# A change to a kernel

A Trainium2 kernel in raw Bass. Each change is traced through the code before it is run; then its result is given, and at the end why.

## The inputs

From the reference program:

~~~python
D_MODEL = 1024
BATCH = 1
SEQ = 512
DEPTH = 2
GRID_W = 64
CTX_LEN = 256
N_MIXERS = 2
N_ATTN_LAYERS = (DEPTH + N_MIXERS - 1) // N_MIXERS
N_GLA_LAYERS = DEPTH // N_MIXERS
RMS_EPS = 1e-6
ATTN_HEAD_DIM = 64
ATTN_HEADS = D_MODEL // ATTN_HEAD_DIM
ATTN_KV_HEADS = 4
ATTN_GROUP = ATTN_HEADS // ATTN_KV_HEADS
WINDOW = 128
ATTN_BLOCK = 128
ATTN_HALO = -(-WINDOW // ATTN_BLOCK) * ATTN_BLOCK
ROPE_THETA = 10000.0
ROPE_AXIS_DIM = ATTN_HEAD_DIM // 2
GLA_HEADS = 4
GLA_KEY_DIM = D_MODEL // 2 // GLA_HEADS
GLA_VAL_DIM = D_MODEL // GLA_HEADS
GLA_GATE_RANK = 16
GLA_GATE_NORM = 16.0
GLA_CHUNK = 64
N_EXPERTS = 16
N_GROUPS = 4
EXPERTS_PER_GROUP = N_EXPERTS // N_GROUPS
TOP_K = 2
D_EXPERT = D_MODEL // 2
MOE_BLOCK = 256
kernel_name = 'hybrid_swa_gla_grouped_moe_dit'
F32 = jnp.float32
_drawn_inputs = setup_inputs
def setup_inputs(seed: int = 0) -> dict:
    key = jax.random.key(seed)
    ks = jax.random.split(key, 23)
    def nrm(k, shape, scale):
        return jax.random.normal(k, shape, F32) * scale
    D = D_MODEL
    qkv_w = ATTN_HEADS * ATTN_HEAD_DIM + 2 * ATTN_KV_HEADS * ATTN_HEAD_DIM
    kd = GLA_HEADS * GLA_KEY_DIM
    vd = GLA_HEADS * GLA_VAL_DIM
    return {
        'x': nrm(ks[0], (BATCH, SEQ, D), 1.0),
        'c': nrm(ks[1], (BATCH, D), 1.0),
        'ctx': nrm(ks[2], (BATCH, CTX_LEN, D), 1.0),
        'c_ctx': nrm(ks[3], (D,), 1.0),
        'ada_w': nrm(ks[4], (DEPTH, D, 6 * D), 0.5 * D ** -0.5),
        'ada_b': nrm(ks[5], (DEPTH, 6 * D), 0.02),
        'norm_mix_g': 1.0 + nrm(ks[6], (DEPTH, D), 0.05),
        'norm_ffn_g': 1.0 + nrm(ks[7], (DEPTH, D), 0.05),
        'final_g': 1.0 + nrm(ks[8], (D,), 0.05),
        'attn_w_qkv': nrm(ks[9], (N_ATTN_LAYERS, D, qkv_w), D ** -0.5),
        'attn_w_o': nrm(ks[10], (N_ATTN_LAYERS, ATTN_HEADS * ATTN_HEAD_DIM, D), (ATTN_HEADS * ATTN_HEAD_DIM) ** -0.5),
        'attn_sinks': nrm(ks[11], (N_ATTN_LAYERS, ATTN_HEADS), 0.5),
        'gla_w_in': nrm(ks[12], (N_GLA_LAYERS, D, 2 * kd + 2 * vd), D ** -0.5),
        'gla_w_a1': nrm(ks[13], (N_GLA_LAYERS, 2, D, GLA_GATE_RANK), D ** -0.5),
        'gla_w_a2': nrm(ks[14], (N_GLA_LAYERS, 2, GLA_GATE_RANK, kd), GLA_GATE_RANK ** -0.5),
        'gla_b_a': nrm(ks[15], (N_GLA_LAYERS, 2, kd), 0.1),
        'gla_norm_g': 1.0 + nrm(ks[16], (N_GLA_LAYERS, GLA_VAL_DIM), 0.05),
        'gla_w_o': nrm(ks[17], (N_GLA_LAYERS, vd, D), vd ** -0.5),
        'router_w': nrm(ks[18], (D, N_EXPERTS), D ** -0.5),
        'router_b': nrm(ks[19], (N_EXPERTS,), 0.01),
        'moe_w_gate': nrm(ks[20], (DEPTH, N_EXPERTS, D, D_EXPERT), D ** -0.5),
        'moe_w_up': nrm(ks[21], (DEPTH, N_EXPERTS, D, D_EXPERT), D ** -0.5),
        'moe_w_down': nrm(ks[22], (DEPTH, N_EXPERTS, D_EXPERT, D), D_EXPERT ** -0.5),
    }
def setup_inputs(seed=0):
    import zlib
    import numpy as np
    out = dict(_drawn_inputs(seed))
    spreads = {}
    factors = {'attn_sinks': 8.0, 'gla_b_a': 3.99, 'gla_norm_g': 3.096}
    for name, (base, spread) in spreads.items():
        noise = np.random.default_rng([zlib.crc32(name.encode()), seed]).standard_normal(out[name].shape)
        drawn = base * np.exp(spread * noise) if base else spread * noise
        out[name] = __import__('jax').numpy.asarray(drawn.astype(out[name].dtype))
    for name, factor in factors.items():
        out[name] = (out[name] * factor).astype(out[name].dtype)
    return out
~~~

## The kernel

This version passes the check below. Parts that the changes do not touch are left out, as marked.

~~~python
from contextlib import ExitStack
import numpy as np
import concourse.bass as bass
from concourse import mybir
from concourse.alu_op_type import AluOpType as ALU
ACT = mybir.ActivationFunctionType
F32 = mybir.dt.float32
I32 = mybir.dt.int32
U32 = mybir.dt.uint32
AX = mybir.AxisListType.X
P = 128
D = 1024
KC = D // P
SEQ, CTX = 512, 256
NL, NX = SEQ // P, CTX // P
NT = NL + NX
GRID_W = 64
EPS = 1e-6
NEG = -1e30
PW = 512
RING = 3
HEADS, HD = 16, 64
HQ = 4
GH, GK, GV = 4, 128, 256
RANK = 16
SUB = 32
NE, NG, EPG = 16, 4, 4
# ... lines 28 to 59 left out
        self.arena, self.at, self.end = arena, at, end
# ... lines 61 to 72 left out
        self.eng, self.sem, self.n, self.base = eng, sem, 0, None
# ... lines 74 to 77 left out
def build(nc, a, out):
    with ExitStack() as ctx:
        sem = lambda name: ctx.enter_context(nc.semaphore(name))
        const_np, coff = constants()
        ncon = const_np.shape[1]
        ARENA = 53100
        arena = ctx.enter_context(nc.sbuf_tensor("arena", [P, ARENA], F32))
        slot_idx = ctx.enter_context(nc.sbuf_tensor("slot_idx", [P, NT * 2], U32))
        table_i = ctx.enter_context(nc.sbuf_tensor("table_i", [P, 32], I32))
        ps = [ctx.enter_context(nc.psum_tensor(f"bank{b}", [P, 512], F32)) for b in range(8)]
        mods = nc.dram_tensor("mods", [2, 2 * 6 * D], F32, kind="Internal").ap()
# ... lines 89 to 92 left out
        X = fixed.take(NT, D)
        rows0 = fixed.at
        rows = fixed.take(6, D)
        hT0 = fixed.at
        hT = fixed.take(KC, NT * P)
# ... lines 98 to 101 left out
        stat = fixed.take(256)
        R0 = fixed.at
        C = lambda k: con[:, coff[k][0]:coff[k][1]]
        ident, ones = C("ident"), C("ones")
        region = lambda at=R0, end=ARENA: Region(arena, at, end)
        ss, ms, rstd = stat[:, 0:32], stat[:, 32:64], stat[:, 64:96]
        r = region()
        hbuf = r.take(2, D)
        junk = r.take(D)
# ... lines 111 to 115 left out
        prob, probT = r.take(2, 640), r.take(2, 640)
# ... lines 117 to 120 left out
        o_tok = region(hT0, R0).take(NT, D)
        oT = qT
        wo_tmp = r.take(512)
        r = region()
        H = r.take(NT, D)
        xg = r.take(D)
        xT = r.take(KC, P)
        sil, hid, hidT, ysb = r.take(DE), r.take(DE), r.take(FC, P), r.take(D)
        comb = r.take(4, D)
        rw = r.take(KC, NE)
        rt = Region(arena, r.at, r.at + 96 * 10 + 200)
        sc, sel, posn, s1, s2, M, t96, t96b, slot = [rt.take(NT, NE) for _ in range(9)]
        gs, gpos, g1, gt = [rt.take(NT, NG) for _ in range(4)]
        c1, c2, slotf = rt.take(NT), rt.take(NT), rt.take(NT, 2)
        r.at = rt.at
# ... lines 136 to 142 stand in the diff
        zq = region(hb_at).take(2, 512)
        a2b = region(hb_at + 1024).take(2, 512)
        ktok, kTg, qTg, Vg, G = r.take(NT, 512), r.take(GH, SEQ), r.take(GH, SEQ), r.take(NT, D), r.take(NL, D)
        xc_at = RING * KC * PW + NL * D
# ... lines 147 to 153 left out
        r3 = region(hb_at, hb_at + 2048)
        qh1, qp = r3.take(SEQ), r3.take(SEQ)
        khat = r3.take(NT, P)
        S_tmp = r3.take(GV)
# ... lines 158 to 165 stand in the diff
        rsg = stat[:, 120:128]
        def ring_panel(slot):
            return ring[:, slot].rearrange("p (k n) -> p k n", k=KC)
        def panel(j):
            return ring_panel(j % RING)
# ... lines 171 to 184 left out
        J_WO0 = ADA + 3
        J_M0 = J_WO0 + 2
        J_GLA = J_M0 + 3
        J_WO1 = J_GLA + 6
        J_M1 = J_WO1 + 2
        consts_loaded, c_loaded, c_silu = sem("consts_loaded"), sem("c_loaded"), sem("c_silu")
        x_in, zeroed, zero_ready = sem("x_in"), sem("zeroed"), sem("zero_ready")
# ... lines 192 to 198 stand in the diff
        qkv_product, z_ready, qkv_turned, qkvT_copied = sem("qkv_product"), sem("z_ready"), sem("qkv_turned"), sem("qkvT_copied")
        scores_done, shift_ready, probs_ready = sem("scores_done"), sem("shift_ready"), sem("probs_ready")
        pa_turned, pb_turned, pa_copied, pb_copied = sem("pa_turned"), sem("pb_turned"), sem("pa_copied"), sem("pb_copied")
        pv_done, sinkarg_ready, sinkexp_ready, o_ready = sem("pv_done"), sem("sinkarg_ready"), sem("sinkexp_ready"), sem("o_ready")
        wo_product, wo_added = [sem("wo_product0"), sem("wo_product1")], [sem("wo_added0"), sem("wo_added1")]
        logits_done, gates_exp, picks_ready, ranks_done = sem("logits_done"), sem("gates_exp"), sem("picks_ready"), sem("ranks_done")
        table_ready, scattered = sem("table_ready"), sem("scattered")
# ... lines 206 to 208 left out
        gathered = [sem("gathered_a"), sem("gathered_b")]
        combined = sem("combined")
        a_product, a_copied, z_product, ln_ready, la_ready = sem("a_product"), sem("a_copied"), sem("z_product"), sem("ln_ready"), sem("la_ready")
        gla_product, gla_evac, gla_turned, glaT_copied, silu_g = sem("gla_product"), sem("gla_evac"), sem("gla_turned"), sem("glaT_copied"), sem("silu_g")
        b_done, b_copied, tails_done, tails_exp = sem("b_done"), sem("b_copied"), sem("tails_done"), sem("tails_exp")
        args_ready, exps_ready, kq_ready, khat_ready = sem("args_ready"), sem("exps_ready"), sem("kq_ready"), sem("khat_ready")
# ... lines 215 to 221 stand in the diff
        MODULE = {"mix0": (0, 0, "norm_mix_g"), "ffn0": (0, 3, "norm_ffn_g"), "mix1": (1, 0, "norm_mix_g"), "ffn1": (1, 3, "norm_ffn_g")}
        ROWSEQ = ["mix0", "ffn0", "mix1", "ffn1", "final"]
        gla_steps = ([(0, t) for t in range(NL)] + [(1, t) for t in range(NT)] + [(n, t) for n in (2, 3) for t in range(NT)]
                     + [(n, t) for n in (4, 5) for t in range(NL)])
        gla_last = [max(m for m, (n, _) in enumerate(gla_steps) if n == k) + 1 for k in range(6)]
        turn_of = {m: i for i, m in enumerate([m for m, (n, t) in enumerate(gla_steps) if n < 2 and t < NL])}
        phases = {}
        def barrier(eng):
            phases[eng.engine] = phases.get(eng.engine, 0) + 1
            eng.drain().then_inc(phase_end, 1)
            eng.wait_ge(phase_end, 4 * phases[eng.engine])
        def wait_panel(eng, j, extra=None):
# ... lines 234 to 237 left out
        def _(sp):
# ... lines 239 to 261 left out
            def experts(l, j0, first_waits, extra):
                s = L[l]
                wg = a["moe_w_gate"][l].rearrange("e (k p) n -> e p k n", p=P)
                wu = a["moe_w_up"][l].rearrange("e (k p) n -> e p k n", p=P)
                wd = a["moe_w_down"][l].rearrange("e (f p) n -> e p f n", p=P)
                for n, w in enumerate((wg, wu, wd)):
                    first_waits[n]()
                    load(j0 + n, w[0], FC if n == 2 else KC)
                sp.wait_ge(table_ready, l + 1)
                nblk = sp.value_load(table_i[0:1, 31:32], min_val=NE, max_val=NE + MAX_EXTRA)
                sp.wait_ge(scattered, 16 * 2 * (NT if l == 0 else NT + NL))
                sp.dma_start(xg, xbuf[0:P, :]).then_inc(s["x_loaded"], 16)
                with sp.Fori(1, nblk) as i:
                    e = sp.value_load(table_i[0:1, bass.ds(i, 1)], min_val=0, max_val=NE - 1)
                    sp.wait_ge(s["x_turned"], i)
                    sp.dma_start(xg, xbuf[bass.ds(i * P, P), :]).then_inc(s["x_loaded"], 16)
                    for n, (w, used) in enumerate(((wg, "gate_done"), (wu, "up_done"), (wd, "down_done"))):
                        sp.wait_ge(s[used], i)
                        src = w[bass.ds(e, 1)].rearrange("o p k n -> (o p) k n")
                        load(j0 + n, src, FC if n == 2 else KC)
# ... lines 282 to 288 stand in the diff
                    sp.wait_ge(L[0][("gate_done", "up_done", "down_done")[n]], n0)
                else:
                    sp.wait_ge(gla_product, gla_last[n - 3])
                load(J_GLA + n, cols(a["gla_w_in"][0], n))
# ... lines 293 to 299 stand in the diff
                sp.dma_start(out[t * P:(t + 1) * P, :], H[:, t]).then_inc(out_stored, 16)
            sp.wait_ge(out_stored, 16 * NL)
        @block.gpsimd
        def _(pool):
# ... lines 304 to 318 left out
                    pool.wait_ge(mods_stored[k], 16 * (js[-1] + 1) // 2)
# ... lines 320 to 356 stand in the diff
                step(nc.gpsimd.tensor_tensor(stat[:, 130:131], C("one"), C("one"), ALU.mult))
                for t in range(T):
                    m = t + (0 if l == 0 else NT)
                    if t >= 2:
                        pool.wait_ge(combined, m - 1)
                    for c in range(2):
                        pool.indirect_dma_start(
# ... lines 364 to 386 stand in the diff
            small(gnrow, a["gla_norm_g"].to_broadcast([P, GV]))
# ... lines 388 to 391 left out
            for n in range(GH * NL):
                pool.wait_ge(og_sq, n + 1)
# ... lines 394 to 439 stand in the diff
                        nc.tensor.matmul(ps[5][:, t * NE:(t + 1) * NE], ones, M[:, t2], start=(t2 == 0), stop=False)
                    nc.tensor.matmul(ps[5][:, t * NE:(t + 1) * NE], C("before"), M[:, t], start=(t == 0), stop=True)
                mm = product(ps[6][:, 0:NE], lambda t: ones, lambda t: M[:, t], T)
                mm.then_inc(ranks_done, 1)
                barrier(pe)
                nblk = pe.value_load(table_i[0:1, 31:32], min_val=NE, max_val=NE + MAX_EXTRA)
                gp, up, dp = panel(j0), panel(j0 + 1), down_panel(j0 + 2)
                def turn_block():
                    for k in range(KC):
                        mm = nc.tensor.transpose(ps[k // 4][:, (k % 4) * P:(k % 4 + 1) * P], xg[:, k * P:(k + 1) * P], ident)
                    mm.then_inc(s["x_turned"], 1)
                pe.wait_ge(s["x_loaded"], 16)
                turn_block()
                with pe.Fori(0, nblk) as i:
                    i16 = i * 16 if extra is None else i * 16 + extra
                    pe.wait_ge(s["xT_act"], i + 1)
                    pe.wait_ge(s["xT_dve"], i + 1)
                    wait_panel(pe, j0, i16)
                    product(ps[2][:], lambda k: xT[:, k, :], lambda k: gp[:, k, :]).then_inc(s["gate_done"], 1)
                    wait_panel(pe, j0 + 1, i16)
                    product(ps[3][:], lambda k: xT[:, k, :], lambda k: up[:, k, :]).then_inc(s["up_done"], 1)
                    pe.wait_ge(s["x_loaded"], i * 16 + 32)
                    turn_block()
                    pe.wait_ge(s["hid_ready"], i + 1)
                    for f in range(FC):
                        mm = nc.tensor.transpose(ps[4][:, f * P:(f + 1) * P], hid[:, f * P:(f + 1) * P], ident)
                    mm.then_inc(s["hid_turned"], 1)
                    pe.wait_ge(s["hidT_ready"], i + 1)
                    wait_panel(pe, j0 + 2, i16)
                    product(ps[5][:], lambda f: hidT[:, f, :], lambda f: dp[:, f, 0:512], FC)
                    product(ps[6][:], lambda f: hidT[:, f, :], lambda f: dp[:, f, 512:1024], FC).then_inc(s["down_done"], 1)
                barrier(pe)
                return nblk
# ... lines 473 to 484 left out
            def ada_fold(j):
# ... lines 486 to 488 left out
                nc.tensor.matmul(ps[6 + j % 2][0:2, :], C("fold"), ada_sum, start=True, stop=True).then_inc(mods_product, 1)
            for j in range(ADA0 + 1):
                if j < ADA0:
                    ada_terms(j)
# ... lines 493 to 499 stand in the diff
                pe.wait_ge(z_ready, m + 1)
# ... lines 501 to 568 left out
            for u in range(U + 2):
# ... lines 570 to 572 left out
                    turn_probs(u - 1)
# ... lines 574 to 587 stand in the diff
                product(ps[2 * d][0:RANK, :], lambda k: wa1[:, k, d * RANK:(d + 1) * RANK], lambda k: hT[:, k, 0:SEQ])
                product(ps[2 * d + 1][0:RANK, 0:CTX], lambda k: wa1[:, k, d * RANK:(d + 1) * RANK],
                        lambda k: hT[:, k, SEQ:SEQ + CTX]).then_inc(a_product, 1)
# ... lines 591 to 619 left out
            for u in range(2 * GH):
# ... lines 621 to 651 left out
                if d == 1:
                    pe.wait_ge(s_masked, u + 1)
                    pe.wait_ge(state_ready, 5 * (u + 1))
                    for t in range(NL):
# ... lines 656 to 660 left out
                        for dd in range(2):
                            nc.tensor.matmul(o, qh[dd][:, t * P:(t + 1) * P], S[dd][:, t, :], start=(dd == 0), stop=False)
# ... lines 663 to 673 stand in the diff
            step = Steps(act, act_steps)
# ... lines 675 to 705 stand in the diff
                    return nc.scalar.copy(xT[:, 0:4, :], ps[0][:].rearrange("p (k n) -> p k n", k=4))
                act.wait_ge(s["x_turned"], 1)
                copy_xT().then_inc(s["xT_act"], 1)
                with act.Fori(0, nblk) as i:
                    act.wait_ge(s["gate_done"], i + 1)
                    nc.scalar.activation(sil, ps[2][:], ACT.Silu).then_inc(s["sil_ready"], 1)
                    act.wait_ge(s["x_turned"], i + 2)
                    copy_xT().then_inc(s["xT_act"], 1)
                    act.wait_ge(s["hid_turned"], i + 1)
                    nc.scalar.copy(hidT.rearrange("p f n -> p (f n)"), ps[4][:]).then_inc(s["hidT_ready"], 1)
                    act.wait_ge(s["down_done"], i + 1)
                    nc.scalar.copy(ysb[:, 0:512], ps[5][:]).then_inc(s["y0_ready"], 1)
                    act.wait_ge(s["y0_ready"], i + 1)
                    act.wait_ge(s["y1_ready"], i + 1)
# ... lines 720 to 725 stand in the diff
                    act.wait_ge(mods_product, j)
                nc.scalar.copy(ada_sum, ps[4 + j % 2][:]).then_inc(ada_copied, 1)
            for j in range(ADA0):
# ... lines 729 to 736 stand in the diff
                copy_ada(ADA0 + m)
                act.wait_ge(qkv_turned, m + 1)
                if n < 2:
                    ins = nc.scalar.copy(qT[:, 4 * n:4 * n + 4, t * P:(t + 1) * P], ps[2 + m % 2][:].rearrange("p (k n) -> p k n", k=4))
# ... lines 741 to 750 left out
            for u in range(U + 1):
# ... lines 752 to 769 left out
                if u >= 1:
# ... lines 771 to 776 left out
                    nc.scalar.copy(probT[:, v % 2, 0:na], ps[4][:, 0:na]).then_inc(pa_copied, 1)
                    if v % HQ == HQ - 1:
                        hh = v // HQ
                        sv = att[:, hh % 2]
# ... lines 781 to 791 stand in the diff
                act.wait_ge(a_product, d + 1)
                nc.scalar.copy(aT[0:RANK, d, 0:SEQ], ps[2 * d][0:RANK, :]).then_inc(a_copied, 1)
                nc.scalar.copy(aT[0:RANK, d, SEQ:SEQ + CTX], ps[2 * d + 1][0:RANK, 0:CTX]).then_inc(a_copied, 1)
# ... lines 795 to 813 left out
            for u in range(2 * GH):
# ... lines 815 to 838 left out
                if d == 1:
                    for t in range(NL):
# ... lines 841 to 843 left out
                            act.wait_ge(og_ready, k - 7)
# ... lines 845 to 854 stand in the diff
            dve.wait_ge(c_silu, 1)
            dve.wait_ge(consts_loaded, 16)
            step(nc.vector.tensor_scalar(csil, csil, 1.0, None, ALU.add))
# ... lines 858 to 862 left out
            def add_bias(j):
# ... lines 864 to 867 left out
                nc.vector.tensor_tensor(ada_out[0:2, j % 2], ps[6 + j % 2][0:2, :], ada_bias[0:2, j % 2], ALU.add).then_inc(mods_added, 1)
            for j in range(ADA0):
# ... lines 870 to 909 stand in the diff
                    step(nc.vector.tensor_tensor(pos[:, :, dl:4], pos[:, :, dl:4], g[:, :, 0:4 - dl], ALU.add))
                    step(nc.vector.tensor_tensor(pos[:, :, 0:4 - dl], pos[:, :, 0:4 - dl], g[:, :, 0:4 - dl], ALU.subtract))
            def route(l):
                T = NT if l == 0 else NL
# ... lines 914 to 972 left out
                for c, s in enumerate((s1, s2)):
                    step(tt(fl(t96), fl(slot), fl(s), ALU.mult))
                    step(nc.vector.tensor_reduce(slotf[:, 0:T, c], t96[:, 0:T], AX, ALU.add))
# ... lines 976 to 978 left out
# ... lines 979 to 986 stand in the diff
                def copy_xT():
                    return nc.vector.tensor_copy(xT[:, 4:8, :], ps[1][:].rearrange("p (k n) -> p k n", k=4))
                dve.wait_ge(s["x_turned"], 1)
                copy_xT().then_inc(s["xT_dve"], 1)
                with dve.Fori(0, nblk) as i:
                    dve.wait_ge(s["sil_ready"], i + 1)
                    dve.wait_ge(s["up_done"], i + 1)
                    nc.vector.tensor_tensor(hid, sil, ps[3][:], ALU.mult).then_inc(s["hid_ready"], 1)
                    dve.wait_ge(s["x_turned"], i + 2)
# ... lines 996 to 1016 stand in the diff
# ... lines 1017 to 1046 left out
            for u in range(U + 2):
# ... lines 1048 to 1078 left out
                if u >= 2 and (u - 2) % HQ == HQ - 1:
# ... lines 1080 to 1090 left out
                    half = HD * (gq % 2)
                    nc.vector.tensor_tensor(o_tok[:, tv, gq * 256:(gq + 1) * 256].rearrange("p (h d) -> p h d", h=HQ),
# ... lines 1093 to 1103 stand in the diff
                t, d = divmod(n, 2)
# ... lines 1105 to 1128 left out
            for u in range(2 * GH):
# ... lines 1130 to 1175 left out
                if d == 1:
                    for t in range(NL):
                        k = h * NL + t
                        dve.wait_ge(og_rstd, k + 1)
                        g = G[:, t, h * GV:(h + 1) * GV]
# ... lines 1181 to 1192 stand in the diff
    import concourse.bacc as bacc
# ... lines 1194 to 1206 left out
~~~

## The check

Each version is built for the chip and then run in the instruction-level simulator with its race detector on. The run must end, and the outputs must be finite and agree with the reference within bounds. A version can fail by a data race, a semaphore race, a deadlock, NaN or inf, wrong values, a read of memory that it has not written, or a refusal by the build. The simulator fills memory that was never written with NaN and refuses most reads of bytes that still belong to an earlier tile. The race detector takes semaphore waits and drains, with what follows from them, as order. Queue order serves between TensorE's matmuls and transposes, except in the row-tile case below; on another engine it does not order a compute instruction's write after an earlier compute instruction's read, whatever the distance. It also counts as data races, when nothing orders them, two engines on one PSUM bank and 32-partition quadrant, reads included; two matmuls from different row tiles of one tiling mode into one bank and quadrant; and two Pool instructions in which different Q7 cores both read or both write the same 16 partitions, the cores being counted from each operand's start partition. A wait on an engine's compute instruction covers its earlier compute instructions. Most reads of SBUF or PSUM bytes last written under another tensor's name are refused, padding included.

## Change 1, to the kernel above

~~~diff
--- before.py
+++ after.py
@@ -136,7 +136,6 @@
         cnt, ext, incl, t16, ovb, tab = [r.take(NE) for _ in range(5)] + [r.take(32)]
         big = r.take(MAX_EXTRA, NE)
         rbrow = r.take(NE)
-        junk2 = comb[:, 0]
         r = region()
         hb_at = r.at
         r.take(2, D)
@@ -158,8 +157,11 @@
         r4 = Region(arena, xc_at, xc_at + 2048)
         S = [r4.take(NL, GV) for _ in range(2)]
         qh, scT = [qh0, qh1], [scT0, scT1]
-        r5 = region(hT0, R0)
+        r5 = region(R0 + 9216, R0 + 15360)
         oTg, grow1, wo_tmp1 = r5.take(KC, SEQ), r5.take(D), r5.take(512)
+        gain = arena[:, R0:R0 + D]
+        junks = {"mix0": junk, "mix1": junk, "ffn0": probT.rearrange("p a b -> p (a b)")[:, 0:D],
+                 "ffn1": arena[:, R0 + 5120:R0 + 5120 + D], "final": xg}
         dec = stat[:, 96:104]
         ssg = stat[:, 104:112]
         msg = stat[:, 112:120]
@@ -192,7 +194,8 @@
         panel_loaded = [sem(f"panel_loaded{s}") for s in range(RING)]
         ada_partial, ada_copied, mods_product, mods_added = sem("ada_partial"), sem("ada_copied"), sem("mods_product"), sem("mods_added")
         mods_stored, bias_loaded = [sem("mods_stored0"), sem("mods_stored1")], [sem("bias_loaded0"), sem("bias_loaded1")]
-        rows_loaded, rows_ready, small_loaded = sem("rows_loaded"), sem("rows_ready"), sem("small_loaded")
+        rows_loaded, gates_loaded, small_loaded = sem("rows_loaded"), sem("gates_loaded"), sem("small_loaded")
+        grow_loaded = sem("grow_loaded")
         phase_end = sem("phase_end")
         sumsq_ready, rstd_ready, normed, h_turned, hT_copied = sem("sumsq_ready"), sem("rstd_ready"), sem("normed"), sem("h_turned"), sem("hT_copied")
         act_steps, dve_steps, pool_steps = sem("act_steps"), sem("dve_steps"), sem("pool_steps")
@@ -215,7 +218,7 @@
         s_done, s_masked, p_done, state_ready, og_done = sem("s_done"), sem("s_masked"), sem("p_done"), sem("state_ready"), sem("og_done")
         og_sq, og_rstd, og_ready = sem("og_sq"), sem("og_rstd"), sem("og_ready")
         out_stored, ones_row = sem("out_stored"), sem("ones_row")
-        SMALL = {"sinks": 16, "router": (48, 144), "gla": 96, "grow1": 112}
+        SMALL = {"sinks": 16, "router": (48, 128), "gla": 96}
         NORM = {"mix0": (list(range(NT)), 0), "ffn0": (list(range(NT)), 6), "mix1": (list(range(NT)), 12),
                 "ffn1": (list(range(NL)), 18), "final": (list(range(NL)), 22)}
         TURN = {"mix0": 0, "wo0": 6, "ffn0": 12, "mix1": 18, "wo1": 24, "ffn1": 28}
@@ -282,7 +285,7 @@
                 sp.wait_ge(s["x_turned"], nblk)
                 sp.dma_start(xg, xbuf[bass.ds(nblk * P, P), :]).then_inc(s["x_loaded"], 16)
                 return nblk
-            n0 = experts(0, J_M0, [lambda: sp.wait_ge(qkv_product, 3 * NT), lambda: sp.wait_ge(wo_product[0], NT),
+            n0 = experts(0, J_M0, [lambda: sp.wait_ge(qkv_product, 3 * NT), lambda: sp.wait_ge(wo_product[0], 2 * NT),
                                    lambda: sp.wait_ge(wo_product[0], 2 * NT)], None)
             for n in range(6):
                 if n < 3:
@@ -293,7 +296,7 @@
             for n in range(2):
                 sp.wait_ge(gla_product, gla_last[3 + n])
                 load(J_WO1 + n, cols(a["gla_w_o"][0], n))
-            experts(1, J_M1, [lambda: sp.wait_ge(gla_product, gla_last[5]), lambda: sp.wait_ge(wo_product[1], NL),
+            experts(1, J_M1, [lambda: sp.wait_ge(gla_product, gla_last[5]), lambda: sp.wait_ge(wo_product[1], 2 * NL),
                               lambda: sp.wait_ge(wo_product[1], 2 * NL)], n0)
             for t in range(NL):
                 sp.wait_ge(normed, NORM["final"][1] + t + 1)
@@ -320,37 +323,47 @@
             load_bias(0)
             load_bias(1)
             store_mods(range(ADA0))
-            def row_loads(name, gates):
-                l, part, gain = MODULE[name]
+            def row_loads(name):
+                l, part, gain_in = MODULE[name]
                 for stream in range(2):
                     for n, q in enumerate((part + 1, part)):
                         src = mods[stream:stream + 1, (l * 6 + q) * D:(l * 6 + q + 1) * D]
                         pool.dma_start(rows[:, 2 * stream + n], src.to_broadcast([P, D])).then_inc(rows_loaded, 16)
-                gr = a[gain][l:l + 1, :].to_broadcast([P, D])
-                pool.dma_start(arena[:, hT0:hT0 + D], gr).then_inc(rows_loaded, 16)
-                if gates:
-                    for stream in range(2):
-                        src = mods[stream:stream + 1, (l * 6 + part + 2) * D:(l * 6 + part + 3) * D]
-                        pool.dma_start(rows[:, 4 + stream], src.to_broadcast([P, D])).then_inc(rows_loaded, 16)
-            def rstds(name):
-                tiles, q0 = NORM[name]
-                for q in range(q0, q0 + len(tiles)):
-                    pool.wait_ge(sumsq_ready, q + 1)
-                    step(nc.gpsimd.tensor_scalar(ms[:, q:q + 1], ss[:, q:q + 1], 1.0 / D, EPS, ALU.mult, ALU.add))
-                    nc.gpsimd.tensor_tensor(rstd[:, q:q + 1], ms[:, q:q + 1], C("neghalf"), ALU.pow).then_inc(rstd_ready, 1)
+                pool.dma_start(gain, a[gain_in][l:l + 1, :].to_broadcast([P, D])).then_inc(rows_loaded, 16)
+            def gate_loads(name):
+                l, part, _ = MODULE[name]
+                for stream in range(2):
+                    src = mods[stream:stream + 1, (l * 6 + part + 2) * D:(l * 6 + part + 3) * D]
+                    pool.dma_start(rows[:, 4 + stream], src.to_broadcast([P, D])).then_inc(gates_loaded, 16)
+            def rstd_tile(name, t):
+                q = NORM[name][1] + t
+                pool.wait_ge(sumsq_ready, q + 1)
+                step(nc.gpsimd.tensor_scalar(ms[:, q:q + 1], ss[:, q:q + 1], 1.0 / D, EPS, ALU.mult, ALU.add))
+                nc.gpsimd.tensor_tensor(rstd[:, q:q + 1], ms[:, q:q + 1], C("neghalf"), ALU.pow).then_inc(rstd_ready, 1)
             def small(dst, src):
                 pool.dma_start(dst, src).then_inc(small_loaded, 16)
             def experts(l):
                 T = NT if l == 0 else NL
+                pool.wait_ge(h_turned, TURN[f"wo{l}"] + T)
                 small(rw, a["router_w"].rearrange("(k p) e -> p k e", p=P))
                 small(rbrow, a["router_b"].unsqueeze(0).to_broadcast([P, NE]))
-                rstds(f"ffn{l}")
+                for t in range(T):
+                    rstd_tile(f"ffn{l}", t)
+                pool.wait_ge(wo_added[l], 2 * T)
+                gate_loads(f"ffn{l}")
                 pool.wait_ge(table_ready, l + 1)
                 for t in range(T):
                     for c in range(2):
                         pool.indirect_dma_start(
                             out=xbuf[:, :], out_offset=bass.IndirectOffsetOnAxis(ap=slot_idx[:, 2 * t + c:2 * t + c + 1], axis=0),
                             in_=H[:, t], in_offset=None).then_inc(scattered, 16)
+                barrier(pool)
+                nxt = "mix1" if l == 0 else "final"
+                pool.wait_ge(scattered, 16 * 2 * (NT if l == 0 else NT + NL))
+                if l == 0:
+                    row_loads("mix1")
+                else:
+                    pool.dma_start(rows[:, 0], a["final_g"].unsqueeze(0).to_broadcast([P, D])).then_inc(rows_loaded, 16)
                 barrier(pool)
                 nblk = pool.value_load(table_i[0:1, 31:32], min_val=NE, max_val=NE + MAX_EXTRA)
                 pool.wait_ge(L[l]["y_stored"], nblk * 16)
@@ -364,23 +377,25 @@
                             out=comb[:, 2 * (t % 2) + c], out_offset=None, in_=ybuf[:, :],
                             in_offset=bass.IndirectOffsetOnAxis(ap=slot_idx[:, 2 * t + c:2 * t + c + 1], axis=0)
                         ).then_inc(gathered[t % 2], 16)
-                barrier(pool)
+                    if t >= 2:
+                        rstd_tile(nxt, t - 2)
+                rstd_tile(nxt, T - 2)
+                rstd_tile(nxt, T - 1)
             barrier(pool)
-            row_loads("mix0", True)
+            row_loads("mix0")
+            gate_loads("mix0")
             step(nc.gpsimd.memset(kT, 0.0))
-            rstds("mix0")
+            for t in range(NT):
+                rstd_tile("mix0", t)
             barrier(pool)
             store_mods(range(ADA0, ADA))
             nc.gpsimd.memset(rows[:, 0], 0.0).then_inc(zero_ready, 1)
             small(sinkrow[:, 0:HEADS], a["attn_sinks"].to_broadcast([P, HEADS]))
             barrier(pool)
             barrier(pool)
-            barrier(pool)
             pool.wait_ge(zeroed, 16 * 2)
-            row_loads("ffn0", True)
+            row_loads("ffn0")
             experts(0)
-            row_loads("mix1", False)
-            rstds("mix1")
             barrier(pool)
             small(wa1, a["wa1"])
             small(a2b[0:RANK + 1], a["a2b"])
@@ -394,46 +409,51 @@
                 step(nc.gpsimd.tensor_scalar(msg[:, n % 8:n % 8 + 1], ssg[:, n % 8:n % 8 + 1], 1.0 / GV, EPS, ALU.mult, ALU.add))
                 nc.gpsimd.tensor_tensor(rsg[:, n % 8:n % 8 + 1], msg[:, n % 8:n % 8 + 1], C("neghalf"), ALU.pow).then_inc(og_rstd, 1)
             barrier(pool)
-            small(grow1, mods[0:1, (6 + 2) * D:(6 + 3) * D].to_broadcast([P, D]))
-            barrier(pool)
-            row_loads("ffn1", True)
+            pool.dma_start(grow1, mods[0:1, (6 + 2) * D:(6 + 3) * D].to_broadcast([P, D])).then_inc(grow_loaded, 16)
+            row_loads("ffn1")
             experts(1)
-            pool.dma_start(rows[:, 0], a["final_g"].unsqueeze(0).to_broadcast([P, D])).then_inc(rows_loaded, 16)
-            rstds("final")
         @block.tensor
         def _(pe):
-            def turn_tiles(name, src, ready_sem, ready0, T):
-                for t in range(T):
-                    g = TURN[name] + t
-                    if ready_sem is not None:
-                        pe.wait_ge(ready_sem, ready0 + t + 1)
-                    if t >= 2:
-                        pe.wait_ge(hT_copied, g - 1)
-                    for k in range(KC):
-                        mm = nc.tensor.transpose(ps[2 * (t % 2) + k // 4][:, (k % 4) * P:(k % 4 + 1) * P],
-                                                 src(t)[:, k * P:(k + 1) * P], ident)
-                    mm.then_inc(h_turned, 1)
+            def turn_tile(name, src, t, ready=None):
+                g = TURN[name] + t
+                if ready is not None:
+                    pe.wait_ge(ready, NORM[name][1] + t + 1)
+                if g >= 2:
+                    pe.wait_ge(hT_copied, g - 1)
+                for k in range(KC):
+                    mm = nc.tensor.transpose(ps[2 * (g % 2) + k // 4][:, (k % 4) * P:(k % 4 + 1) * P],
+                                             src[:, k * P:(k + 1) * P], ident)
+                mm.then_inc(h_turned, 1)
             def product(bank, lhsT, rhs, n=KC):
                 for k in range(n):
                     mm = nc.tensor.matmul(bank, lhsT(k), rhs(k), start=(k == 0), stop=(k == n - 1))
                 return mm
-            def out_project(l, oTx, T, j0, extra):
+            def out_project(l, src, oTx, T, j0, extra):
+                for t in range(T):
+                    turn_tile(f"wo{l}", src[:, t], t)
                 for n in range(2):
                     wait_panel(pe, j0 + n, extra)
-                    for t in range(T):
-                        m = n * T + t
-                        if m >= 4:
-                            pe.wait_ge(wo_added[l], m - 3)
-                        product(ps[4 + m % 4][:], lambda k: oTx[:, k, t * P:(t + 1) * P],
-                                lambda k: panel(j0 + n)[:, k, :]).then_inc(wo_product[l], 1)
+                for t in range(T + 2):
+                    if t < T:
+                        pe.wait_ge(hT_copied, TURN[f"wo{l}"] + t + 1)
+                        for n in range(2):
+                            m = 2 * t + n
+                            if m >= 3:
+                                pe.wait_ge(wo_added[l], m - 2)
+                            product(ps[4 + m % 3][:], lambda k: oTx[:, k, t * P:(t + 1) * P],
+                                    lambda k: panel(j0 + n)[:, k, :]).then_inc(wo_product[l], 1)
+                    if 1 <= t <= T:
+                        turn_tile(f"ffn{l}", H[:, t - 1], t - 1, normed)
+                    if t >= 2:
+                        v = t - 2
+                        if v == 0:
+                            pe.wait_ge(small_loaded, SMALL["router"][l])
+                        pe.wait_ge(hT_copied, TURN[f"ffn{l}"] + v + 1)
+                        mm = product(ps[7][:, v * NE:(v + 1) * NE], lambda k: hT[:, k, v * P:(v + 1) * P], lambda k: rw[:, k, :])
+                mm.then_inc(logits_done, 1)
             def experts(l, j0, extra):
                 T = NT if l == 0 else NL
                 s = L[l]
-                pe.wait_ge(small_loaded, SMALL["router"][l])
-                pe.wait_ge(hT_copied, TURN[f"ffn{l}"] + T)
-                for t in range(T):
-                    mm = product(ps[4][:, t * NE:(t + 1) * NE], lambda k: hT[:, k, t * P:(t + 1) * P], lambda k: rw[:, k, :])
-                mm.then_inc(logits_done, 1)
                 pe.wait_ge(picks_ready, l + 1)
                 for t in range(T):
                     for t2 in range(t):
@@ -493,7 +513,8 @@
                 if j >= 1:
                     ada_fold(j - 1)
             barrier(pe)
-            turn_tiles("mix0", lambda t: hbuf[:, t % 2], normed, NORM["mix0"][1], NT)
+            for t in range(NT):
+                turn_tile("mix0", hbuf[:, t % 2], t, normed)
             barrier(pe)
             def turn_z(m):
                 n = m // NT
@@ -574,14 +595,11 @@
                 if u >= 2:
                     values(u - 2)
             barrier(pe)
-            turn_tiles("wo0", lambda t: o_tok[:, t], None, 0, NT)
-            pe.wait_ge(hT_copied, TURN["wo0"] + NT)
-            out_project(0, oT, NT, J_WO0, None)
-            barrier(pe)
-            turn_tiles("ffn0", lambda t: H[:, t], normed, NORM["ffn0"][1], NT)
+            out_project(0, o_tok, oT, NT, J_WO0, None)
             n0 = experts(0, J_M0, None)
             extra = n0 * 16 - 16
-            turn_tiles("mix1", lambda t: hbuf[:, t % 2], normed, NORM["mix1"][1], NT)
+            for t in range(NT):
+                turn_tile("mix1", hbuf[:, t % 2], t, normed)
             barrier(pe)
             pe.wait_ge(small_loaded, SMALL["gla"])
             for d in range(2):
@@ -663,11 +681,7 @@
                             mm = nc.tensor.matmul(o, scT[dd][:, t, :], v, start=False, stop=(dd == 1))
                         mm.then_inc(og_done, 1)
             barrier(pe)
-            turn_tiles("wo1", lambda t: G[:, t], None, 0, NL)
-            pe.wait_ge(hT_copied, TURN["wo1"] + NL)
-            out_project(1, oTg, NL, J_WO1, extra)
-            barrier(pe)
-            turn_tiles("ffn1", lambda t: H[:, t], normed, NORM["ffn1"][1], NL)
+            out_project(1, G, oTg, NL, J_WO1, extra)
             experts(1, J_M1, extra)
         @block.scalar
         def _(act):
@@ -675,31 +689,29 @@
             act.wait_ge(c_loaded, 16)
             act.wait_ge(consts_loaded, 16)
             nc.scalar.activation(csil, cT, ACT.Exp, scale=-1.0).then_inc(c_silu, 1)
-            def squares(name):
-                tiles, q0 = NORM[name]
-                jk = junk if name.startswith("mix") else junk2
-                for t in tiles:
-                    q = q0 + t
-                    nc.scalar.activation(jk, X[:, t], ACT.Square, accum_out=ss[:, q:q + 1]).then_inc(sumsq_ready, 1)
-                    act.wait_ge(sumsq_ready, q + 1)
-            def copy_turned(name, dst, T):
-                for t in range(T):
-                    g = TURN[name] + t
-                    act.wait_ge(h_turned, g + 1)
-                    for half in range(2):
-                        ins = nc.scalar.copy(dst[:, 4 * half:4 * half + 4, t * P:(t + 1) * P],
-                                             ps[2 * (t % 2) + half][:].rearrange("p (k n) -> p k n", k=4))
-                        if half:
-                            ins.then_inc(hT_copied, 1)
-                        else:
-                            step(ins)
+            def square_tile(name, t):
+                q = NORM[name][1] + t
+                nc.scalar.activation(junks[name], X[:, t], ACT.Square, accum_out=ss[:, q:q + 1]).then_inc(sumsq_ready, 1)
+                act.wait_ge(sumsq_ready, q + 1)
+            def copy_turned(name, dst, t):
+                g = TURN[name] + t
+                act.wait_ge(h_turned, g + 1)
+                step(nc.scalar.copy(dst[:, 0:4, t * P:(t + 1) * P], ps[2 * (g % 2)][:].rearrange("p (k n) -> p k n", k=4)))
+                nc.scalar.copy(dst[:, 4:8, t * P:(t + 1) * P],
+                               ps[2 * (g % 2) + 1][:].rearrange("p (k n) -> p k n", k=4)).then_inc(hT_copied, 1)
             def experts(l):
                 s = L[l]
-                squares(f"ffn{l}")
-                copy_turned(f"ffn{l}", hT, NT if l == 0 else NL)
                 T = NT if l == 0 else NL
+                for t in range(T):
+                    copy_turned(f"wo{l}", oT if l == 0 else oTg, t)
+                for t in range(T + 1):
+                    if t < T:
+                        act.wait_ge(wo_added[l], 2 * (t + 1))
+                        square_tile(f"ffn{l}", t)
+                    if t >= 1:
+                        copy_turned(f"ffn{l}", hT, t - 1)
                 act.wait_ge(logits_done, l + 1)
-                nc.scalar.activation(sc[:, 0:T].rearrange("p a b -> p (a b)"), ps[4][:, 0:T * NE], ACT.Exp, scale=-1.0).then_inc(gates_exp, 1)
+                nc.scalar.activation(sc[:, 0:T].rearrange("p a b -> p (a b)"), ps[7][:, 0:T * NE], ACT.Exp, scale=-1.0).then_inc(gates_exp, 1)
                 barrier(act)
                 nblk = act.value_load(table_i[0:1, 31:32], min_val=NE, max_val=NE + MAX_EXTRA)
                 def copy_xT():
@@ -720,6 +732,14 @@
                     act.dma_start(ybuf[bass.ds(i * P, P), :], ysb).then_inc(s["y_stored"], 16)
                     act.wait_ge(s["y_stored"], i * 16 + 16)
                 barrier(act)
+                nxt = "mix1" if l == 0 else "final"
+                for t in range(T):
+                    act.wait_ge(combined, t + 1 + (0 if l == 0 else NT))
+                    square_tile(nxt, t)
+                    if l == 0 and t >= 1:
+                        copy_turned("mix1", hT, t - 1)
+                if l == 0:
+                    copy_turned("mix1", hT, T - 1)
             def copy_ada(j):
                 act.wait_ge(ada_partial, j + 1)
                 if j >= 1:
@@ -729,8 +749,10 @@
                 copy_ada(j)
             barrier(act)
             act.wait_ge(x_in, 16 * NT)
-            squares("mix0")
-            copy_turned("mix0", hT, NT)
+            for t in range(NT):
+                square_tile("mix0", t)
+            for t in range(NT):
+                copy_turned("mix0", hT, t)
             barrier(act)
             for m in range(3 * NT):
                 n, t = divmod(m, NT)
@@ -781,11 +803,7 @@
                         act.wait_ge(sinkarg_ready, hh + 1)
                         nc.scalar.activation(sv[:, 32:32 + HQ], sv[:, 32:32 + HQ], ACT.Exp).then_inc(sinkexp_ready, 1)
             barrier(act)
-            copy_turned("wo0", oT, NT)
-            barrier(act)
             experts(0)
-            squares("mix1")
-            copy_turned("mix1", hT, NT)
             barrier(act)
             act.wait_ge(ones_row, 1)
             for d in range(2):
@@ -845,10 +863,7 @@
                         nc.scalar.activation(S[1][:, t, :], ps[6 + k % 2][:, 0:GV], ACT.Square, accum_out=ssg[:, k % 8:k % 8 + 1]).then_inc(og_sq, 1)
                         act.wait_ge(og_sq, k + 1)
             barrier(act)
-            copy_turned("wo1", oTg, NL)
-            barrier(act)
             experts(1)
-            squares("final")
         @block.vector
         def _(dve):
             step = Steps(dve, dve_steps)
@@ -870,40 +885,41 @@
                 add_bias(j)
             barrier(dve)
             rowcount = [0]
-            def prepare_rows(name, gates):
-                rowcount[0] += 5 + 2 * gates
+            def prepare_rows(name):
+                rowcount[0] += 5
                 dve.wait_ge(rows_loaded, 16 * rowcount[0])
                 for stream in range(2):
                     step(nc.vector.scalar_tensor_tensor(out=rows[:, 2 * stream], in0=rows[:, 2 * stream], scalar=1.0,
-                                                        in1=arena[:, hT0:hT0 + D], op0=ALU.add, op1=ALU.mult))
-                nc.vector.memset(stat[:, 128:129], 0.0).then_inc(rows_ready, 1)
-            def norms(name):
-                tiles, q0 = NORM[name]
-                for t in tiles:
-                    q = q0 + t
-                    st = 0 if t < NL else 1
-                    dve.wait_ge(rstd_ready, q + 1)
-                    if name.startswith("mix"):
-                        if t >= 2:
-                            dve.wait_ge(h_turned, TURN[name] + t - 1)
-                        h = hbuf[:, t % 2]
+                                                        in1=gain, op0=ALU.add, op1=ALU.mult))
+            def norm_tile(name, t):
+                q = NORM[name][1] + t
+                st = 0 if t < NL else 1
+                dve.wait_ge(rstd_ready, q + 1)
+                if name == "final":
+                    nc.vector.scalar_tensor_tensor(out=H[:, t], in0=X[:, t], scalar=rstd[:, q:q + 1], in1=rows[:, 0],
+                                                   op0=ALU.mult, op1=ALU.mult).then_inc(normed, 1)
+                    return
+                h = H[:, t]
+                if name.startswith("mix"):
+                    h = hbuf[:, t % 2]
+                    if t >= 2:
+                        dve.wait_ge(h_turned, TURN[name] + t - 1)
+                step(nc.vector.scalar_tensor_tensor(out=h, in0=X[:, t], scalar=rstd[:, q:q + 1], in1=rows[:, 2 * st],
+                                                    op0=ALU.mult, op1=ALU.mult))
+                nc.vector.tensor_tensor(h, h, rows[:, 2 * st + 1], ALU.add).then_inc(normed, 1)
+            def out_project(l, T, grow, tmp):
+                for t in range(T + 1):
+                    for n in range(2 if t < T else 0):
+                        m = 2 * t + n
+                        dve.wait_ge(wo_product[l], m + 1)
+                        step(nc.vector.tensor_tensor(tmp, ps[4 + m % 3][:], grow(t)[:, n * 512:(n + 1) * 512], ALU.mult))
+                        xs = X[:, t, n * 512:(n + 1) * 512]
+                        nc.vector.tensor_tensor(xs, xs, tmp, ALU.add).then_inc(wo_added[l], 1)
+                        dve.wait_ge(wo_added[l], m + 1)
+                    if t == 0:
+                        prepare_rows(f"ffn{l}")
                     else:
-                        h = H[:, t]
-                    if name == "final":
-                        nc.vector.scalar_tensor_tensor(out=h, in0=X[:, t], scalar=rstd[:, q:q + 1], in1=rows[:, 0],
-                                                       op0=ALU.mult, op1=ALU.mult).then_inc(normed, 1)
-                        continue
-                    step(nc.vector.scalar_tensor_tensor(out=h, in0=X[:, t], scalar=rstd[:, q:q + 1], in1=rows[:, 2 * st],
-                                                        op0=ALU.mult, op1=ALU.mult))
-                    nc.vector.tensor_tensor(h, h, rows[:, 2 * st + 1], ALU.add).then_inc(normed, 1)
-            def out_project(l, T, grow, tmp):
-                for m in range(2 * T):
-                    n, t = divmod(m, T)
-                    dve.wait_ge(wo_product[l], m + 1)
-                    step(nc.vector.tensor_tensor(tmp, ps[4 + m % 4][:], grow(t)[:, n * 512:(n + 1) * 512], ALU.mult))
-                    xs = X[:, t, n * 512:(n + 1) * 512]
-                    nc.vector.tensor_tensor(xs, xs, tmp, ALU.add).then_inc(wo_added[l], 1)
-                    dve.wait_ge(wo_added[l], m + 1)
+                        norm_tile(f"ffn{l}", t - 1)
             def places(pos, s, g):
                 for dl in (1, 2, 3):
                     step(nc.vector.tensor_tensor(g[:, :, 0:4 - dl], s[:, :, 0:4 - dl], s[:, :, dl:4], ALU.is_ge))
@@ -979,8 +995,6 @@
             def experts(l):
                 s = L[l]
                 T = NT if l == 0 else NL
-                prepare_rows(f"ffn{l}", True)
-                norms(f"ffn{l}")
                 route(l)
                 barrier(dve)
                 nblk = dve.value_load(table_i[0:1, 31:32], min_val=NE, max_val=NE + MAX_EXTRA)
@@ -996,21 +1010,30 @@
                     copy_xT().then_inc(s["xT_dve"], 1)
                     dve.wait_ge(s["down_done"], i + 1)
                     nc.vector.tensor_copy(ysb[:, 512:1024], ps[6][:]).then_inc(s["y1_ready"], 1)
-                for t in range(T):
-                    m = t + (0 if l == 0 else NT)
-                    base = 0 if l == 0 else 3 * 32
-                    dve.wait_ge(gathered[t % 2], base + 32 * (t // 2 + 1))
-                    ya, yb = comb[:, 2 * (t % 2)], comb[:, 2 * (t % 2) + 1]
-                    grow = rows[:, 4 if t < NL else 5]
-                    step(nc.vector.tensor_scalar(ya, ya, c1[:, t:t + 1], None, ALU.mult))
-                    step(nc.vector.scalar_tensor_tensor(out=ya, in0=yb, scalar=c2[:, t:t + 1], in1=ya, op0=ALU.mult, op1=ALU.add))
-                    step(nc.vector.tensor_tensor(ya, ya, grow, ALU.mult))
-                    nc.vector.tensor_tensor(X[:, t], X[:, t], ya, ALU.add).then_inc(combined, 1)
-                    dve.wait_ge(combined, m + 1)
                 barrier(dve)
+                dve.wait_ge(gates_loaded, 32 * (l + 2))
+                if l == 0:
+                    prepare_rows("mix1")
+                else:
+                    dve.wait_ge(rows_loaded, 16 * (rowcount[0] + 1))
+                for t in range(T + 1):
+                    if t < T:
+                        m = t + (0 if l == 0 else NT)
+                        base = 0 if l == 0 else 3 * 32
+                        dve.wait_ge(gathered[t % 2], base + 32 * (t // 2 + 1))
+                        ya, yb = comb[:, 2 * (t % 2)], comb[:, 2 * (t % 2) + 1]
+                        grow = rows[:, 4 if t < NL else 5]
+                        step(nc.vector.tensor_scalar(ya, ya, c1[:, t:t + 1], None, ALU.mult))
+                        step(nc.vector.scalar_tensor_tensor(out=ya, in0=yb, scalar=c2[:, t:t + 1], in1=ya, op0=ALU.mult, op1=ALU.add))
+                        step(nc.vector.tensor_tensor(ya, ya, grow, ALU.mult))
+                        nc.vector.tensor_tensor(X[:, t], X[:, t], ya, ALU.add).then_inc(combined, 1)
+                        dve.wait_ge(combined, m + 1)
+                    if t >= 1:
+                        norm_tile("mix1" if l == 0 else "final", t - 1)
             dve.wait_ge(x_in, 16 * NT)
-            prepare_rows("mix0", True)
-            norms("mix0")
+            prepare_rows("mix0")
+            for t in range(NT):
+                norm_tile("mix0", t)
             barrier(dve)
             for m in range(3 * NT):
                 n, t = divmod(m, NT)
@@ -1093,11 +1116,9 @@
                                             ps[6 + hh % 2][:].rearrange("p (h d) -> p h d", h=HQ)[:, :, half:half + HD],
                                             sv[:, 48:48 + HQ].unsqueeze(2).to_broadcast([P, HQ, HD]), ALU.mult).then_inc(o_ready, 1)
             barrier(dve)
+            dve.wait_ge(gates_loaded, 32)
             out_project(0, NT, lambda t: rows[:, 4 if t < NL else 5], wo_tmp)
-            barrier(dve)
             experts(0)
-            prepare_rows("mix1", False)
-            norms("mix1")
             barrier(dve)
             nc.vector.memset(aT[0:32], 1.0).then_inc(ones_row, 1)
             for n in range(2 * NT):
@@ -1181,12 +1202,9 @@
                         nc.vector.scalar_tensor_tensor(out=g, in0=ps[6 + k % 2][:, 0:GV], scalar=rsg[:, k % 8:k % 8 + 1], in1=g,
                                                        op0=ALU.mult, op1=ALU.mult).then_inc(og_ready, 1)
             barrier(dve)
-            dve.wait_ge(small_loaded, SMALL["grow1"])
+            dve.wait_ge(grow_loaded, 16)
             out_project(1, NL, lambda t: grow1, wo_tmp1)
-            barrier(dve)
             experts(1)
-            dve.wait_ge(rows_loaded, 16 * (rowcount[0] + 1))
-            norms("final")
 _INS = ["x", "ctx", "ada_w", "ada_b", "norm_mix_g", "norm_ffn_g", "final_g", "attn_w_qkv", "attn_w_o", "attn_sinks",
         "gla_w_in", "gla_norm_g", "gla_w_o", "router_w", "router_b", "moe_w_gate", "moe_w_up", "moe_w_down"]
 def kernel(**inputs):
~~~

### Trace

1. Hunks in order.
- Line 136: `junk2` goes.
- Line 158: `r5` (`oTg`, `grow1`, `wo_tmp1`) moves to R0+9216; `gain` is R0..R0+1024; `junks` gives a square sink per norm.
- Lines 192, 215: `rows_ready` goes; `gates_loaded` and `grow_loaded` appear; `SMALL` changes.
- Lines 282, 293: the expert panel waits become 2T.
- Pool: split row and gate loads, per-tile rstds, next-layer rows loaded between two barriers, gathers after the second.
- PE: out projection, ffn turns and logits in one loop (banks 4-6, 0-3, 7).
- ACT and DVE: matching loops; combine and the next norm are interleaved; barriers are removed.

2. Barriers. Does each engine still meet the same number? One barrier after `out_project` is gone from each of PE, ACT, DVE and pool in layer 0 (pool's run of three becomes two after the sink load), and one each in layer 1. Inside `experts`, PE, ACT and DVE keep one before and one after the expert loop. Pool has one after the scatters and one after the row loads. That is two each, and the tail barrier after the gathers has moved ahead of them. The counts match.

3. Arena after R0, in floats. H 0..6144, xg ..7168, xT ..8192, sil and hid ..9216, hidT ..9728, ysb ..10752, comb ..14848, rw ..14976, then `rt` (984 used) ..15960, followed by the counters and `rbrow`. GLA: 2048 of hb, ktok ..5120, kTg ..7168, qTg ..9216, Vg ..15360, G ..19456. So `r5` lies exactly over Vg: oTg 9216..13312, grow1 ..14336, wo_tmp1 ..14848, which is 5632 of 6144. Vg is dead after the GLA barrier. rw starts at 14848, where wo_tmp1 ends. `rbrow` falls in G, which PE still transposes, but pool first does `wait_ge(h_turned, TURN["wo1"] + T)` = 28, after all four G turns. That closes layer 1.

4. `gain` over H[:,0] and hbuf[:,0]. Could a norm overwrite it before it is used? `prepare_rows` reads it in two `step` instructions, each waited, before `norm_tile` 0 writes. For mix1 the DMA into R0 could overtake a scatter reading H; pool waits `scattered` 192 first. In layer 1 only rows[:,0] is loaded, and its last reader, norm ffn1, precedes DVE's barrier. DVE writes H for final only after the second barrier, which pool reaches after `scattered` 320. The mix1 junk at 2048..3072 is H[:,2], equally released.

5. Counts. rows_loaded: mix0 5, ffn0 10, mix1 15, ffn1 20, final 21; `rowcount[0] + 1` = 21. gates_loaded: 32, then 64 and 96, matching `32 * (l + 2)`. The ffn gates overwrite rows 4 and 5 only after `wo_added[l]` 2T, and DVE's wait for 32 precedes that. small_loaded: sinks 16, router 48, three GLA loads 96, router 128. grow1 has its own semaphore. No later increment can fill an earlier wait, since each new batch is issued behind a barrier or behind a semaphore that follows that wait.

6. Out projection banks. m uses 4+m%3. m=3 reuses bank 4 and waits `wo_added` ≥ 1; m=11 uses bank 6 and waits ≥ 9, which is m=8 added. Turns: the `TURN` bases are even, so g%2 equals t%2; g=12 waits hT_copied 11, g=13 waits 12. Logits are now in bank 7, and ACT now reads ps[7]. The rank matmuls in banks 5 and 6 follow `picks_ready`, after DVE's last add. No conflict in these.

7. Does the new pipeline cycle? T=6. PE t=0: products 0 and 1. t=1: products 2 and 3 (wait wo_added 1), then turn H0 on normed 7. DVE t=0: adds, prepare rows; t=1: adds 3 and 4, norm 0 on rstd 7. ACT t=0: wo_added 2, square 0; pool makes the rstd. ACT t=1: wo_added 4, square 1, copy H0 on h_turned 13. PE t=2: products 4 and 5 need wo_added 2 and 3, turn H1 needs norm 1 (square 1 done), logits 0 need hT_copied 13. Middle t=4: turn H3 needs copy 1, which ACT makes at its t=2 after wo_added 6. Last: DVE t=6 norm 5, PE t=6 turn 5, ACT t=6 copy 5, PE t=7 logits 5. It ends; layer 1 is the same with T=4.

8. Overwrites there: ACT writes hT, which is o_tok in layer 0. ACT copies all wo turns before any ffn copy, each copy waits its turn, and the sixth h_turned covers every o_tok read. In layer 1 oTg is outside hT. The product of tile t waits its own copy. Closed by the order of ACT's loops.

9. Combine loop. Pool t=2: wait combined 1, gather 2 into comb pair 0, rstd 0. DVE t=1: combine 1, norm 0. ACT t=0 square 0 on combined 1; t=1 square 1, copy 0. DVE t=2: combine 2, norm 1, whose rstd comes at pool t=3 after combined 2. Norm 2 waits h_turned 19, the turn of tile 0; PE tile 2 waits hT_copied 19, from ACT t=1. Last: pool does rstd 4 and 5 after the loop; DVE t=5 norms 4, t=6 norms 5. Layer 1: base 96 on `gathered`, combined from 7. The final junk xg was last read by PE before the barrier. No cycle.

10. Panels. Products now alternate both wo panels, so neither is free before the last tile's products; both load waits are for 2T. The third slot still waits for its qkv or GLA use. Pe waits both panels before its loop.

11. Layer 0 addresses. H writes for tiles 0-3 now run while PE reads oT = qT and DVE writes wo_tmp; ACT writes probT while rw and rbrow are loaded. The offsets of qT, probT and wo_tmp depend on lines 111-120, left out. If qT lay over H[:,3], norm ffn0 of tile 3 could race with the products. hbuf and junk take only the first 3072, so the printed lines do not decide it. No printed line shows an overlap.

12. DVE and ACT same-engine reuse: `tmp` is rewritten only after `wait_ge(wo_added[l], m + 1)`; the square sink after sumsq_ready; hbuf after h_turned. slot_idx is rewritten in layer 1 after every gather was waited for through `gathered`. All operands are of forms already used, with no PSUM operand on pool.

13. Weighing. Counts, barriers, banks and the printed address sums all close. The riskiest new access is the `gain` DMA into R0 for mix1, closed by `pool.wait_ge(scattered, ...)`, beside the unseen placement of qT against H. The forecast is a pass, with a layer 0 overlap race as the main residual risk.

Verdict before the run: it passes the check (chance of passing: 77 in 100).

### Result

The version passed the check.

## Why change 1 passed

A near version failed with a semaphore race:

~~~text
SemaphoreRace: Pool (I-643) increments semaphore 119:small_loaded from 112 to 128 and is not ordered after DVE (I-8353)'s wait for it >= 112, which can be met by Pool (I-636) (incremented it to 112) and also by this update: on hardware the wait may pass after either.
~~~

From that version to this one:

~~~diff
--- before.py
+++ after.py
@@ -196,4 +196,5 @@
         mods_stored, bias_loaded = [sem("mods_stored0"), sem("mods_stored1")], [sem("bias_loaded0"), sem("bias_loaded1")]
         rows_loaded, gates_loaded, small_loaded = sem("rows_loaded"), sem("gates_loaded"), sem("small_loaded")
+        grow_loaded = sem("grow_loaded")
         phase_end = sem("phase_end")
         sumsq_ready, rstd_ready, normed, h_turned, hT_copied = sem("sumsq_ready"), sem("rstd_ready"), sem("normed"), sem("h_turned"), sem("hT_copied")
@@ -218,5 +219,5 @@
         og_sq, og_rstd, og_ready = sem("og_sq"), sem("og_rstd"), sem("og_ready")
         out_stored, ones_row = sem("out_stored"), sem("ones_row")
-        SMALL = {"sinks": 16, "router": (48, 144), "gla": 96, "grow1": 112}
+        SMALL = {"sinks": 16, "router": (48, 128), "gla": 96}
         NORM = {"mix0": (list(range(NT)), 0), "ffn0": (list(range(NT)), 6), "mix1": (list(range(NT)), 12),
                 "ffn1": (list(range(NL)), 18), "final": (list(range(NL)), 22)}
@@ -409,5 +410,5 @@
                 nc.gpsimd.tensor_tensor(rsg[:, n % 8:n % 8 + 1], msg[:, n % 8:n % 8 + 1], C("neghalf"), ALU.pow).then_inc(og_rstd, 1)
             barrier(pool)
-            small(grow1, mods[0:1, (6 + 2) * D:(6 + 3) * D].to_broadcast([P, D]))
+            pool.dma_start(grow1, mods[0:1, (6 + 2) * D:(6 + 3) * D].to_broadcast([P, D])).then_inc(grow_loaded, 16)
             row_loads("ffn1")
             experts(1)
@@ -1202,5 +1203,5 @@
                                                        op0=ALU.mult, op1=ALU.mult).then_inc(og_ready, 1)
             barrier(dve)
-            dve.wait_ge(small_loaded, SMALL["grow1"])
+            dve.wait_ge(grow_loaded, 16)
             out_project(1, NL, lambda t: grow1, wo_tmp1)
             experts(1)
~~~

The wait most easily broken is DVE's wait for `grow1`. In the kernel before the change, `small(grow1, ...)` raised `small_loaded` to 112, and a `barrier(pool)` stood between it and the router loads. DVE's wait came before its matching barrier, so no router load could fill it. The change removes that barrier.

Pool now issues `small(rw, ...)` after only `pool.wait_ge(h_turned, TURN[f"wo{l}"] + T)`, that is 28. PE's turns and ACT's copies reach 28 with no step by DVE. In the near version the `rw` load therefore raised `small_loaded` from 112 to 128 while DVE's wait for 112 might still be pending. The message names exactly that: Pool I-643 against DVE I-8353. The rule behind the message: an increment that could also meet a wait must be ordered after it or after the increments that the wait counts. The DMA page adds that in-flight DMAs sharing a semaphore can fill each other's counts before the data has landed.

The version that passed sends `grow1` to `grow_loaded`, which has one increment of 16 and `dve.wait_ge(grow_loaded, 16)`. `small_loaded` then goes from 96 to 128 with only the full total awaited by `SMALL["router"]`. `gates_loaded` is safe otherwise: `pool.wait_ge(wo_added[l], 2 * T)` follows DVE's wait for 32.

The trace in hindsight. The forecast was right. Step 5 decided it: it recounted `small_loaded` as 16, 48, 96, 128, noted that "grow1 has its own semaphore", and gave the ordering reason for every batch. It did not show that h_turned at 28 can be reached without DVE, which is why that separate semaphore is needed; step 13 instead named the `gain` DMA as riskiest. Step 11 rested on the left-out addresses of qT, probT and wo_tmp; the pass settles that doubt for the simulator, and nothing about a chip run, which is not run.

To carry over. When a change removes a barrier between two loads that count on one semaphore, check for each intermediate wait that the next load's increment is ordered after it or after the increments that it counts; a wait on other engines' progress gives neither order unless that progress itself follows the waiter's wait or those increments.
